# A change to a kernel

A Trainium2 kernel in Tile. Each change is traced through the code before it is run; then its result is given, and at the end why.

## The inputs

From the reference program:

~~~python
D_MODEL = 1024
BATCH = 1
SEQ = 512
DEPTH = 1
GRID_W = 64
CTX_LEN = 256
EPS = 1e-6
GLA_HEADS = 4
GLA_DK = D_MODEL // 2 // GLA_HEADS
GLA_DV = D_MODEL // GLA_HEADS
GLA_QK = GLA_HEADS * GLA_DK
GLA_V = GLA_HEADS * GLA_DV
GLA_RANK = 16
GLA_TAU = 16.0
GLA_CHUNK = 64
SSM_INNER = 2 * D_MODEL
SSM_HEADDIM = 64
SSM_HEADS = SSM_INNER // SSM_HEADDIM
SSM_GROUPS = 4
SSM_HPG = SSM_HEADS // SSM_GROUPS
SSM_STATE = 128
SSM_BC = SSM_GROUPS * SSM_STATE
SSM_CONV = 4
CONV_LEFT = 2
SSM_CONV_DIM = SSM_INNER + 2 * SSM_BC
SSM_CHUNK = 128
D_FF = ((8 * D_MODEL // 3 + 255) // 256) * 256
IN_WIDTHS = (GLA_QK, GLA_QK, GLA_V, GLA_V, GLA_RANK, GLA_RANK,
             SSM_INNER, SSM_INNER, SSM_BC, SSM_BC, SSM_HEADS, SSM_HEADS,
             D_MODEL, D_MODEL)
D_IN = sum(IN_WIDTHS)
_first_inputs = first_inputs
_narrow_inputs = first_inputs
DEPTH_2 = 2
HEAD_DIM = 64
A_GROUPS = 4
A_WIDTH = A_GROUPS * HEAD_DIM
A_CHUNK = 128
B_HEADS = 4
B_WIDTH = B_HEADS * HEAD_DIM
def setup_inputs(seed=0):
    out = dict(first_inputs(seed))
    for name, value in second_inputs(seed + 1).items():
        if name != "x":
            out[name + "_2"] = value
    return out
def setup_inputs(seed=0):
    import zlib
    import numpy as np
    out = dict(_drawn_inputs(seed))
    spreads = {}
    factors = {}
    for name, (base, spread) in spreads.items():
        noise = np.random.default_rng([zlib.crc32(name.encode()), seed]).standard_normal(out[name].shape)
        drawn = base * np.exp(spread * noise) if base else spread * noise
        out[name] = __import__('jax').numpy.asarray(drawn.astype(out[name].dtype))
    for name, factor in factors.items():
        out[name] = (out[name] * factor).astype(out[name].dtype)
    return out
~~~

## The kernel

This version passes the check below. Parts that the changes do not touch are left out, as marked.

~~~python
from contextlib import ExitStack, nullcontext
import numpy as np
import concourse.bass as bass
import concourse.tile as tile
from concourse import mybir
F32 = mybir.dt.float32
F32R = mybir.dt.float32r
BF = mybir.dt.bfloat16
I32 = mybir.dt.int32
AF = mybir.ActivationFunctionType
OP = mybir.AluOpType
PSUM = bass.MemoryType.PSUM
DRAM = bass.MemoryType.DRAM
P = 128
D = 1024
S = 512
CTX = 256
NK = D // P
FF = 2816
NF = FF // P
EPS = 1e-6
# ... lines 22 to 29 left out
def _tok(w, kk, n):
    K, C = w.shape
    return np.ascontiguousarray(
        w.reshape(K // (P * kk), kk, P, C // n, n).transpose(3, 0, 2, 1, 4).reshape(C // n, K // (P * kk), P, kk * n))
# ... lines 34 to 40 left out
        self.at, self.parts, self.n = {}, [], 0
# ... lines 42 to 44 left out
        self.at[name] = (self.n, a.shape[1])
        self.parts.append(a)
        self.n += a.shape[1]
def prep(x):
    A = {}
    g = {k: np.asarray(v) for k, v in x.items()}
    w_in = g["w_in"][0]
    off, at = 0, {}
    for n, w in zip(_NAMES, _WIDTHS):
        at[n] = (off, w)
# ... lines 55 to 70 left out
    A["w_bcx"] = np.stack([_feat(np.concatenate(
        [cols("bm", 128 * i, 128 * i + 128), cols("cm", 128 * i, 128 * i + 128), cols("xs", 512 * i, 512 * i + 512)], 1))
        for i in range(4)])
    A["w_z"] = _tok(cols("z"), 4, 256)
    A["w_ga"] = _feat(cols("ga"))
    A["w_gb"] = _feat(cols("gb"))
    A["w_pa"] = _feat(g["w_pa"][0])
    A["w_pb"] = np.stack([_feat(g["w_pb"][0][1024 * i:1024 * i + 1024]) for i in range(2)])
    A["w_out"] = _tok(g["w_out"][0], 2, 512)
    A["w_g"] = _feat(g["w_gate"][0])
    A["w_u"] = _feat(g["w_up"][0])
    A["w_dn"] = _tok(g["w_down"][0], 2, 512)
    up = np.zeros((32, 2, 512), np.float32)
    up[:16, 0] = g["gla_up_f"][0]
    up[16:, 1] = g["gla_up_b"][0]
    A["up"] = up.reshape(32, 1024)
    A["fnw"] = np.ascontiguousarray(g["final_norm_w"][None])
    A["dsk"] = np.ascontiguousarray(g["d_skip"])
    pk = _Pack()
    c2 = np.stack([_col(g["c"][0]), _col(g["c_ctx"])], 2)
    pk.add("c2", c2.reshape(P, 16))
# ... lines 92 to 100 left out
    pk.add("cw", g["conv_w"][0].T.reshape(24, P, 4).transpose(1, 0, 2).reshape(P, 96))
    pk.add("cb", _col(g["conv_b"][0]))
    pk.add("dtb", _pad(np.concatenate([g["dt_bias_f"][0], g["dt_bias_b"][0]])[:, None], P))
    pk.add("alog", _pad(np.concatenate([g["a_log_f"][0], g["a_log_b"][0]])[:, None], P))
    A["cols"] = np.concatenate(pk.parts, 1)
    for l in range(2):
        w = g["w_in_2"][l]
        qc = w[:, 1536:2048].reshape(D, 8, 64)
# ... lines 109 to 116 stand in the diff
        A[f"w2o{l}"] = _tok(np.concatenate([wo[:512], wo[512:].reshape(2, 4, 64, D).transpose(1, 0, 2, 3).reshape(512, D)]),
                            2, 512)
        A[f"w2u{l}"] = _feat(g["w_up_2"][l])
        A[f"w2d{l}"] = _tok(g["w_down_2"][l], 2, 512)
        A[f"w2a{l}"] = np.ascontiguousarray(g["w_ada_2"][l])
# ... lines 122 to 133 stand in the diff
            A[f"{n}{l}"] = np.ascontiguousarray(g[n + "_2"][l].reshape(1, -1))
        qk = _Pack()
        for n in ("ln1_g", "ln1_b", "ln2_g", "ln2_b"):
            qk.add(n, _col(g[n + "_2"][l]))
        qk.add("fnw", _col(g["final_norm_w"]))
        qk.add("c", _col(g["c_2"][0]))
        qk.add("cw", g["conv_w_2"][l].T.reshape(2 * NF, P, 3).transpose(1, 0, 2).reshape(P, 6 * NF))
        qk.add("cb", _col(g["conv_b_2"][l]))
        qk.add("bs", g["a_bs_2"][l].T)
        for n in "kv":
            p_ = g[f"c_pos_{n}_2"][l].T
            qk.add("pos" + n, np.concatenate([p_, p_], 0))
        A[f"cols{l}"] = np.concatenate(qk.parts, 1)
# ... lines 147 to 150 left out
    ck2.add("DT", np.stack([np.where(df >= 0, np.exp(lgm[h] * np.maximum(df, 0)), 0) for h in range(4)], 1).reshape(P, 512))
    hd = np.arange(2)[None, :] * 2 + (i // 64)[:, None]
    ck2.add("XI", np.exp(lgm[hd][:, :, None] * (i + 1.0)).reshape(P, 256))
    ck2.add("ZE", np.exp(lgm[None, :] * (127.0 - i)[:, None]) / 8)
    ck2.add("GL", np.exp(lgm[hd] * 128.0))
    inv = np.power(np.float32(10000.0), -np.arange(32, dtype=np.float32) / np.float32(32)).astype(np.float32)
    ang = (np.arange(S, dtype=np.float32)[:, None] * inv[None, :]).astype(np.float64)
    for n, f in (("COS", np.cos), ("SIN", np.sin)):
        ck2.add(n, f(ang).reshape(4, P, 32).transpose(1, 0, 2).reshape(P, P))
    cm = np.zeros((S, 32))
    cm[:, :31] = (np.arange(31) * 16 + 31)[None, :] <= np.arange(S)[:, None]
    ck2.add("CM", cm.reshape(4, P, 32).transpose(1, 0, 2).reshape(P, P))
# ... lines 163 to 165 left out
    A["consts2"] = np.concatenate(ck2.parts, 1)
    ck = _Pack()
    ck.add("ident", np.eye(P))
    A["lvm"] = np.concatenate([(i[:, None] // (2 * m) == i[None, :] // (2 * m)) & (i[:, None] // m != i[None, :] // m)
# ... lines 170 to 182 left out
def build(tc, I, out, at, dbg=None, stop=None):
    nc = tc.nc
    V, SC, G, PE = nc.vector, nc.scalar, nc.gpsimd, nc.tensor
    M_, A_, S_ = OP.mult, OP.add, OP.subtract
    es = ExitStack()
    cp = es.enter_context(tc.tile_pool(name="cp", bufs=1))
    wp = es.enter_context(tc.tile_pool(name="wp", bufs=3))
# ... lines 190 to 219 left out
    def T(shape, tag, bufs=1, dt=F32, pool=None):
        return new(pool or pools[-1], shape, dt, tag, bufs)
    def W(tag, bufs=1, n=512, pool=None):
        return T([P, n], tag, bufs, F32, pool)
# ... lines 224 to 230 left out
            self.pool = self.es.enter_context(tc.tile_pool(name=nm("ps"), bufs=1, space=PSUM))
# ... lines 232 to 235 left out
    def PS(tag="sm"):
        return new(banks[-1].pool, [P, 512], F32, tag, banks[-1].tags[tag])
    def act(o, i, f, bias=0.0, scale=1.0, acc=None):
        ins = SC.activation(o, i, f, bias=bias, scale=scale, **({"accum_out": acc} if acc is not None else {}))
        note(o, ins)
        if acc is not None:
            note(acc, ins)
    def copy(o, i, scale=1.0):
        note(o, SC.activation(o, i, AF.Copy, scale=scale))
    def tt(o, a, b, op, e=V):
        note(o, e.tensor_tensor(o, a, b, op=op))
    def ts(o, a, s1, s2, op0, op1=None, e=V):
        if op1 is None:
            note(o, e.tensor_scalar(o, a, s1, None, op0=op0))
        else:
            note(o, e.tensor_scalar(o, a, s1, s2, op0=op0, op1=op1))
    def stt(o, a, s, b, op0, op1, e=V):
        note(o, e.scalar_tensor_tensor(o, a, s, b, op0=op0, op1=op1))
    def mm(o, l, r, st, sp):
        return note(o, PE.matmul(o, l, r, start=st, stop=sp))
    def load(o, i):
        return note(o, nc.sync.dma_start(o, i))
    def memset(o, v):
        return note(o, V.memset(o, v))
# ... lines 260 to 276 left out
    def rsq(a):
        tt(a, a, mhalf.to_broadcast(list(a.shape)), OP.pow, e=G)
    ident = con("ident")
    def tr(o, i):
        p = i.shape[0]
        note(o, PE.transpose(o, i, ident[:p, :p]))
    def wload(src, n=1024):
        raw = new(wp, [P, n], F32, "wr", 3)
        i = load(raw, src)
        if late[0]:
            tc.add_manual_dep(i.ins, late[0], nosync, reason="not before")
        return raw
    late = [None]
    spare = [False]
    def feed(src, n=1024, soon=True, gate=None, e=V):
        with tc.high_priority() if soon else nullcontext():
            raw = wload(src, n)
            if gate is not None:
                r2 = raw.rearrange("p (k c) -> p k c", k=2)
                tt(r2, r2, gate[:, None, :].to_broadcast([P, 2, 512]), M_, e=G)
            hi = new(wp, [P, n], F32R, "wh", 3)
            lo = new(wp, [P, n], F32R, "wl", 3)
            if spare[0]:
                ts(hi, raw, 1.0, None, M_)
                tt(lo, raw, hi.bitcast(F32), S_, e=G)
            else:
                copy(hi, raw)
                tt(lo, raw, hi.bitcast(F32), S_, e=e)
        return hi, lo
# ... lines 306 to 312 stand in the diff
        if pace:
            tc.add_manual_dep(first.ins, pace.pop(0), nosync, reason="pace")
        mm(o, L[0], R[1], False, False)
        mm(o, L[1], R[0], False, sp)
    def tap(n, a):
        if dbg is not None and n in dbg:
            load(dbg[n], a)
    def c4(a, nch=4):
        return a.rearrange("p (c t) -> p c t", c=nch)
    def row_rs(rows, e=EPS):
        n = len(rows)
        ss = T([P, 8], "ss8", 2)
        for t in range(n):
            for j in range(2):
                sq = W("sq")
                act(sq, rows[t][j], AF.Square, acc=ss[:, 2 * t + j:2 * t + j + 1])
        rs = T([P, 4], "rs4", 2)
        v = ss.rearrange("p (t j) -> p t j", j=2)
        tt(rs[:, :n], v[:, :n, 0], v[:, :n, 1], A_)
        ts(rs[:, :n], rs[:, :n], 1.0 / D, e, M_, A_)
        rsq(rs[:, :n])
        return rs
    def row_T(rows, k):
        p = PS()
        for t in range(len(rows)):
            tr(p[:, t * P:(t + 1) * P], rows[t][k // 4][:, (k % 4) * P:(k % 4) * P + P])
        return p
    qp = es.enter_context(tc.tile_pool(name="qp", bufs=1))
    def cond_col(src, bias, cc, k0, plus, tag):
        r = qp.tile([P, NK], F32, name=tag)
        sums = []
# ... lines 344 to 346 left out
        for j in range(2):
            acc = W("cacc", NC[0])
# ... lines 349 to 355 left out
            s2, s3 = T([P, 2, 512], "rsc", 1, BF), T([P, 512], "qx", 1, BF)
# ... lines 357 to 368 left out
    def silu_cols(src, tag):
        c1, th = qp.tile([P, NK], F32, name=tag), qp.tile([P, NK], F32, name=tag + "t")
        act(th, src, AF.Tanh, scale=0.5)
        stt(th, th, 1.0, src, A_, M_)
        ts(c1, th, 0.5, None, M_)
        return [c1[:, k:k + 1] for k in range(NK)]
    def to_row(c, scale, name):
        t = qp.tile([P, NK], F32, name=name)
        ts(t, c, scale, None, M_)
        d = dp.tile([NK, P], F32, name=name + "d")
        load(d.rearrange("k p -> p k"), t)
        return d.rearrange("k p -> (k p)")[None, :].to_broadcast([P, D])
    def row(d, tag, bufs=1):
        r = W(tag, bufs, 1024)
        load(r, d)
# ... lines 384 to 389 left out
    def conditions():
        for l, src, bias, n0, gs in ((-1, I["wa"], I["ba"], 2, 0.5), (0, I["w2a0"], I["b2a0"], 0, 1.0),
                                     (1, I["w2a1"], I["b2a1"], 0, 1.0)):
            for i, n in list(enumerate(("sh1", "sc1", "g1", "sh2", "sc2", "g2")))[n0:]:
                for r in cond_col(src, bias, cc if l < 0 else cc2, 1024 * (i - n0), 1.0 if n[:2] == "sc" else 0.0,
# ... lines 395 to 397 left out
                    yield
    mod = {}
    parts = conditions()
    NC = [2, 2]
    def more(n):
        for _ in range(n):
            next(parts, None)
    hs = ExitStack()
    pe1 = ExitStack()
    ap = es.enter_context(tc.tile_pool(name="ap", bufs=1))
# ... lines 408 to 413 stand in the diff
        hC.append([t[:, :CTX], t[:, CTX:]])
    with phase("start"):
        cs = T([P, NK, 32], "cs")
        memset(cs, 0.0)
        th = T([P, 16], "th")
        act(th, col("c2"), AF.Tanh, scale=0.5)
        stt(th, th, 1.0, col("c2"), A_, M_)
        ts(cs[:, :, :2], th.rearrange("p (k j) -> p k j", j=2), 0.5, None, M_)
        ba1 = T([P, NK], "ba1")
        ts(ba1, col("ba_sc"), 1.0, None, A_)
        rows = {}
        for name, n in (("x", S), ("ctx", CTX)):
            rows[name] = [[W(name, 2 * n // P), W(name, 2 * n // P)] for _ in range(n // P)]
        wa = {}
# ... lines 428 to 448 stand in the diff
            for hf in range(2):
                if b:
# ... lines 451 to 458 stand in the diff
            for i in range(4):
                tr(pada[:, i * P:(i + 1) * P], t[:, i * P:(i + 1) * P])
            m = T([P, 4, 2], "m", 2)
            note(m, V.tensor_reduce(m, pada.rearrange("p (i a j) -> p i j a", i=4, a=4)[:, :, :2], axis=mybir.AxisListType.X,
                                    op=A_))
            ks = slice(2 * b, 2 * b + 2)
            def c2(a):
                return a[:, ks][:, :, None].to_broadcast([P, 2, 2])
# ... lines 467 to 469 left out
            for i in range(2):
                k = 2 * b + i
                p = row_T(rows["x"], k)
# ... lines 473 to 477 left out
                p = row_T(rows["ctx"], k)
                n = W("cT", 2, CTX)
                copy(n, p[:, :CTX])
                t = W("hc", 2, CTX)
                ts(t, n, m[:, 2 + i, 1:2], m[:, i, 1:2], M_, A_)
                ts(hC[k][0], t, 1.0, None, M_)
                tt(hC[k][1], t, hC[k][0].bitcast(F32), S_, e=G)
            for k in (2 * b, 2 * b + 1):
                for n, w in enumerate(first):
                    w = [a[:, k * P:(k + 1) * P] for a in w]
                    for i, j in ((0, 0), (0, 1), (1, 0)):
                        st, sp = k == 0 and i + j == 0, k == NK - 1 and i == 1
                        mm(pl[n], w[i], hT[k][j], st, sp)
                        if n != 1:
                            o = 128 * n
                            mm(pc[:, o:o + CTX], w[i], hC[k][j], st and n == 0, sp and n == 2)
        pc = (pc[:, :CTX], None, pc[:, CTX:])
        for l in range(2):
            load(Cl[l], I[f"cols{l}"])
    cc2 = silu_cols(lcol(0, "c"), "cc2")
    def ftile(src, ctx=False):
        w_ = feed(src)
        pl = PS("acc")
        pc = PS("acc") if ctx else None
        for k in range(NK):
            w = [a[:, k * P:(k + 1) * P] for a in w_]
            for i, j in ((0, 0), (0, 1), (1, 0)):
                st, sp = k == 0 and i + j == 0, k == NK - 1 and i == 1
                mm(pl, w[i], hT[k][j], st, sp)
                if ctx:
                    mm(pc[:, :CTX], w[i], hC[k][j], st, sp)
        return pl, pc
    def ttile(srcs, ctx=False):
        pl = [PS("acc"), PS("acc")]
        pc = PS("acc") if ctx else None
        for u in range(2):
            w_ = feed(srcs[u])
            for t in range(6 if ctx else 4):
                o = (pl[t // 2] if t < 4 else pc)[:, (t % 2) * 256:(t % 2) * 256 + 256]
                for kk in range(4):
                    k = 4 * u + kk
                    h = hT[k] if t < 4 else hC[k]
                    tok = (t if t < 4 else t - 4) * P
# ... lines 521 to 526 stand in the diff
    sp_gb = dp.tile([NK, P, S], F32, name="sp_gb")
    sp_yb = dp.tile([NK, P, S], F32, name="sp_yb")
    NE, NL = 2, 1
    NH = 1
# ... lines 531 to 537 stand in the diff
        act(t, pg, AF.Tanh, scale=0.5)
        load(dst, t)
    def load_T(src):
        r = []
        for k in range(NK):
            t = W("evl", NL, pool=hp)
            load(t, src[k])
            hl = [T([P, S], "act", 25, F32R, ap) for _ in range(2)]
            split(t, hl)
            r.append(hl)
        return r
    def gemm_T(src, rhs, tag="acc"):
        w_ = feed(src)
        p = PS(tag)
        for k in range(NK):
            mm3(p, [a[:, k * P:(k + 1) * P] for a in w_], rhs[k], k == 0, k == NK - 1)
        return p
    def spill(dst, p, tag="evs", bufs=1, scale=1.0):
        t = W(tag, bufs, pool=hp)
        copy(t, p, scale=scale)
        load(dst, t)
    def gla_B(h):
        a = T([P, 2 * (S + CTX)], "ga")
        parts = [(d, ctx, a[:, d * (S + CTX) + ctx * S:d * (S + CTX) + (S + CTX if ctx else S)])
                 for d in range(2) for ctx in (False, True)]
        m = []
# ... lines 564 to 570 stand in the diff
            memset(m[-1][:, :, 0:1], 0.0)
            ts(m[-1][:, :, 1:129], c4(p[:, :n], n // P), bias, 0.0, A_, OP.min)
        act(a, a, AF.Exp, scale=-1.0)
        act(a, a, AF.Ln, bias=1.0)
        for (d, ctx, v), b in zip(parts, m):
            nch = (CTX if ctx else S) // P
            tt(b[:, :, 1:129], b[:, :, 1:129], c4(v, nch), S_)
            f = b.rearrange("p c t -> p (c t)")
            scan(f, rm[:, :nch * 129], f)
        return m[0], m[2], m[1], m[3]
    def gla_dense(h, first=None):
        d = {}
        pq = first[0] if first else ftile(I["w_qk"][h, 0])[0]
        d["q"] = W("q", 2)
        copy(d["q"], pq, scale=float(P) ** -0.5)
        pk, pkc = first[1:] if first else ftile(I["w_qk"][h, 1], ctx=True)
        d["k"] = W("k", 2)
        copy(d["k"], pk)
        d["kc"] = W("kc", 1, CTX)
        copy(d["kc"], pkc[:, :CTX])
        (v0, v1), vc = ttile(I["w_v"][h], ctx=True)
        d["v"], d["vc"] = _Rows(W("v0", 2), W("v1", 2)), _Rows(W("vc"))
        for t, b in zip(d["v"].t + d["vc"].t, (v0, v1, vc)):
            copy(t, b)
        return d
    def gla_gate(h, d):
        rp, _ = ttile(I["w_r"][h])
        d["g"] = _Rows(W("g0"), W("g1"))
        for i in range(2):
            t = d["g"].t[i]
            act(t, rp[i], AF.Tanh, scale=0.5)
            stt(t, t, 1.0, rp[i], A_, M_)
    def gla_scan(h, d):
# ... lines 604 to 649 left out
        for c in range(4):
            sl = slice(c * P, (c + 1) * P)
            mm(p[:, sl], k[:, sl], q[:, sl], True, True)
        copy(att, p, scale=2.0)
        for m in (64, 32, 16, 8, 4, 2, 1):
# ... lines 655 to 674 left out
            for c in range(4):
                sl = slice(c * P, (c + 1) * P)
                mm(p[:, sl], ek[:, sl], eq[:, sl], True, True)
            V.copy_predicated(c4(att), lv[m].bitcast(I32)[:, None, :].to_broadcast([P, 4, P]), c4(p))
# ... lines 679 to 682 left out
        tt(c4(qb), Bb[:, :, 128:129].to_broadcast([P, 4, P]), Bb[:, :, 0:128], S_)
        act(qb, qb, AF.Exp, scale=1 / 16)
        tt(qb, qb, q, M_)
        on = _Rows(W("on0"), W("on1"))
        for hf in range(2):
            po = PS()
            for cc in range(2):
                c = 2 * hf + cc
                sl = slice(c * P, (c + 1) * P)
                o = po[:, cc * 256:(cc + 1) * 256]
                mm(o, att[:, sl], v[c], True, False)
                mm(o, qf[:, sl], Sf[c], False, False)
                mm(o, qb[:, sl], Sb[c], False, True)
            ss = T([P, 2], "ss", 2)
            for cc in range(2):
                sq = W("sq")
                act(sq[:, :256], po[:, cc * 256:(cc + 1) * 256], AF.Square, acc=ss[:, cc:cc + 1])
            ts(ss, ss, 4.0 / 256, 4 * EPS, M_, A_)
            rsq(ss)
            for cc in range(2):
                c = 2 * hf + cc
                stt(on[c], po[:, cc * 256:(cc + 1) * 256], ss[:, cc:cc + 1], d["g"][c], M_, M_)
        for j in range(2):
            pt = PS()
# ... lines 707 to 713 stand in the diff
        ts(nA, nA, -1.0, None, M_)
        e6 = T([R, 6], "e6")
        for n, o, nch in ((S, 0, 4), (CTX, S, 2)):
            raw, bias = lrT[:R, o:o + n], col("dtb")[:R]
            e, u, l, r = [W(*i)[:R, :n] for i in (("ex", 2), ("ex", 2), ("kt", 2), ("kt", 2))]
            act(e, raw, AF.Abs, bias=bias)
            act(e, e, AF.Exp, scale=-1.0)
            ts(u, e, 1.0, None, A_)
            act(l, u, AF.Ln)
            ts(r, u, -1.0, None, A_)
            tt(e, e, r, S_)
# ... lines 725 to 727 left out
            dt = W("att")[:R, :n]
            ts(dt, raw, bias, 0.0, A_, OP.max)
            tt(dt, dt, l, A_)
            a = T([P, 2 * (S + CTX)], "ga")[:R, :nch * 129].rearrange("p (c t) -> p c t", t=129)
            memset(a[:, :, 0:1], 0.0)
            ts(a[:, :, 1:129], c4(dt, nch), nA, None, M_)
            ac = T([P, 4, 129], "B00", 2)[:R, :nch]
            scan(ac.rearrange("p c t -> p (c t)"), rm[:R, :nch * 129], a.rearrange("p c t -> p (c t)"))
            if nch == 4:
                load(sp_A, ac.rearrange("p c t -> p (c t)"))
            act(e6[:, 0 if nch == 4 else 4:4 if nch == 4 else 6], ac[:, :, 128], AF.Exp)
            X, Q, E1, E2 = [c4(W(*t)[:R, :n], nch) for t in (("ek", 3), ("eq", 3), ("on0",), ("on1",))]
            copy(X[0:32], ac[0:32, :, 1:129])
            copy(X[32:64], ac[32:64, :, 0:128])
            tt(Q, ac[:, :, 128:129].to_broadcast([R, nch, P]), X, S_)
            act(E1, X, AF.Exp)
            act(E2, Q, AF.Exp)
            w, it = [c4(W(t, 3)[:R, :n], nch) for t in ("ek", "eq")]
# ... lines 746 to 748 left out
            if nch == 4:
                ts(Q, d3, 1e-37, None, OP.max)
                act(Q, Q, AF.Ln)
                tt(X[0:32], X[0:32], Q[0:32], S_)
# ... lines 753 to 755 left out
                for c2 in range(2):
                    pt = PS()
                    for cc in range(2):
                        for i, a_ in enumerate((X, d3, it, w)):
                            tr(pt[:, (cc * 4 + i) * R:(cc * 4 + i + 1) * R], a_[:, 2 * c2 + cc])
                    copy(TM[:, 2 * c2:2 * c2 + 2].rearrange("p a b c -> p (a b c)"), pt)
            else:
                pt = PS()
                for c in range(2):
                    tr(pt[:, c * R:(c + 1) * R], w[:, c])
                copy(TC.rearrange("p a b -> p (a b)"), pt[:, :2 * R])
        load(sp_e, e6)
        load(EA.rearrange("p a b -> p (a b)"), sp_e.rearrange("a b -> (a b)")[None, :].to_broadcast([P, R * 6]))
        load(dsk, I["dsk"].to_broadcast([P, 32]))
        ts(cwh.rearrange("p a b -> p (a b)"), col("cw"), 0.5, None, M_)
        ts(cbh, col("cb"), 0.5, None, M_)
    sp_A = dp.tile([R, 516], F32, name="sp_A")
    sp_e = dp.tile([R, 6], F32, name="sp_e")
    TM = hp.tile([P, 4, 4, R], F32, name="TM")
    TC = hp.tile([P, 2, R], F32, name="TC")
    EA = hp.tile([P, R, 6], F32, name="EA")
    dsk = hp.tile([P, 32], F32, name="dsk")
    cwh = hp.tile([P, 24, 4], F32, name="cwh")
# ... lines 779 to 788 stand in the diff
        load(rm, I["rm"])
        lv = {m: lvm[:, i] for i, m in enumerate((64, 32, 16, 8, 4, 2, 1))}
        ssd_steps()
        spare[0] = True
        B = gla_B(0)
        gates = iter([(I["w_ga"][j], sp_ga[j]) for j in range(NK)] + [(I["w_gb"][j], sp_gb[j]) for j in range(NG)])
        for h in range(4):
            d = gla_dense(h, (pl[1], pl[2], pc[2]) if h == 0 else None)
            gla_gate(h, d)
            for _ in range(GT0[h]):
# ... lines 799 to 803 left out
            for _ in range(GT1[h]):
# ... lines 805 to 808 left out
    if stop == "gla":
        hs.close()
        pe1.close()
        with phase("tap"):
            for i in range(NK):
                t = W("t")
                load(t, sp_oa[i])
                tap(f"oT{i}h", t)
        es.close()
        return
    def hb(a, n=8):
        return a[:, :, None].to_broadcast([P, n, 64])
# ... lines 821 to 827 stand in the diff
        for tap_, d in ((0, 2), (1, 1), (3, -1)):
            o = av[:, :, d:] if d > 0 else av[:, :, :width + d]
            i = pv[:, :, :width - d] if d > 0 else pv[:, :, -d:]
            stt(o, i, cwh[:, ct, tap_:tap_ + 1], o, M_, A_)
        th = W(tag, bufs)[:, :n]
        act(th, a, AF.Tanh)
        stt(th, th, 1.0, a, A_, M_)
        return th
    def transposed(o, i, nch):
        pt = PS("dtr")
        for c in range(nch):
            tr(pt[:, c * P:(c + 1) * P], i[:, c * P:(c + 1) * P])
        copy(o, c4(pt[:, :nch * P], nch))
    def ssd_dense(g):
        d = {}
        U = I["w_bcx"][g]
        pl, pc = ftile(U[0], ctx=True)
        bm = conv(pl, 16 + g, S, 64, "bm", 1)
        bc = conv(pc[:, :CTX], 16 + g, CTX, CTX)
        d["bt"] = W("bt", 2)
        transposed(c4(d["bt"]), bm, 4)
        btc = W("btc", 1, CTX)
        transposed(c4(btc, 2), bc, 2)
        pl, _ = ftile(U[1])
        d["cm"] = conv(pl, 20 + g, S, 64, "cm", 2)
        pt = PS("dtr")
        for c in range(4):
            sl = slice(c * P, (c + 1) * P)
            mm(pt[:, sl], bm[:, sl], d["cm"][:, sl], True, True)
# ... lines 857 to 860 left out
        for i in range(4):
            pl, pc = ftile(U[2 + i], ctx=True)
            o = slice(i * P, (i + 1) * P)
# ... lines 864 to 866 left out
        for f, (c0, c1), s_ in ((0, (0, 1), d["Sf"]), (1, (1, 0), d["Sb"])):
            rows = slice(32 * f + 8 * g, 32 * f + 8 * g + 8)
# ... lines 869 to 878 left out
    def ssd_z(g, d):
        d["sz"] = T([P, 4, 512], "sz")
        for j in range(2):
            pl, _ = ttile(I["w_z"][2 * g + j])
# ... lines 883 to 887 left out
    def ssd_scan(g, d):
# ... lines 889 to 894 left out
        before = mL.bitcast(I32)[:, None, :].to_broadcast([P, 4, P])
# ... lines 896 to 909 left out
        for c in range(4):
            sl = slice(c * P, (c + 1) * P)
# ... lines 912 to 995 left out
    es.enter_context(psum(acc=2, sm=2, tp=1, o=1, ab=1, o2=1))
# ... lines 997 to 1007 left out
    def con2(n):
        o, w = at[4][n]
        return K2[:, o:o + w]
    def tok(a, t):
        return [b[:, t * P:(t + 1) * P] for b in a]
    def gemm_R(src, lhs, use, tags, toks=(0, 1, 2, 3), gate=None, kept=None):
# ... lines 1014 to 1018 left out
        for n, u in units:
            if n not in b:
                b[n] = [PS(g) for g in tags[n]]
            w_ = again.get((n, u)) or feed(src[n, u], gate=None if gate is None else gate[:, n * 512:(n + 1) * 512])
# ... lines 1023 to 1050 left out
    def fold(g, b, sc, sh):
        s_ = T([P, NK], "fs")
# ... lines 1053 to 1059 left out
    def rms_rows(t, e=EPS):
# ... lines 1061 to 1064 left out
        rs = T([P, 1], "rs1", 2)
# ... lines 1066 to 1069 left out
    def rms_first(t):
        rs = rms_rows(t)
# ... lines 1072 to 1076 left out
    def rms_last(t):
        rs = rms_rows(t)
# ... lines 1079 to 1081 left out
    def ln_stats(t):
# ... lines 1083 to 1087 left out
        rs = T([P, 1], "brs", 2)
# ... lines 1089 to 1091 left out
    def ln_rows(t):
        e = SC if t == 1 else V
        mv, rs = ln_stats(t)
# ... lines 1095 to 1103 left out
    class First:
        def __init__(self, srcs):
            self.srcs = srcs
        def half(self, hh, i):
# ... lines 1108 to 1128 left out
    def boundary(src, lhs, gate, tags, norm, fs, tag, first, after=None, trs=(("sm",), ("tp", "o"))):
        hh = [pair(tag) for _ in range(NK)] if fs else None
        fs = fs and fs()
        kept = {}
        for i in range(2):
# ... lines 1134 to 1139 left out
            rows = [norm(t) for t in (2 * i, 2 * i + 1)]
# ... lines 1141 to 1197 left out
    first = First([I["w_g"][0], I["w_u"][0], I["w_g"][1]])
    hh = boundary(I["w_out"][:, 2:], lambda i: mg[4:], g1, (B1, B0), rms_first,
# ... lines 1200 to 1208 left out
        act(t, pg, AF.Tanh, scale=0.5)
# ... lines 1210 to 1219 left out
    hh = ffn(ffn1, I["w_dn"], add_gated(g2), add_gated(g2), g2, True, rms_last,
# ... lines 1221 to 1226 left out
    def norm64(a, gg, bb):
        st = T([P, 16], "n64", 2)
        b8 = lambda x: x[:, :, None].to_broadcast([P, 8, 64])
        note(st, V.tensor_reduce(st[:, 0:8], g64(a), axis=mybir.AxisListType.X, op=A_))
        ts(st[:, 0:8], st[:, 0:8], 1.0 / 64, None, M_)
        tt(g64(a), g64(a), b8(st[:, 0:8]), S_)
        sq = W("ro")
        tt(sq, a, a, M_, e=G)
        V.tensor_reduce(st[:, 8:16], g64(sq), axis=mybir.AxisListType.X, op=A_)
        ts(st[:, 8:16], st[:, 8:16], 1.0 / 64, LN_EPS, M_, A_)
# ... lines 1237 to 1239 left out
        tt(a2, a2, gg[:, None, :].to_broadcast([P, 2, 256]), M_)
        tt(a2, a2, bb[:, None, :].to_broadcast([P, 2, 256]), A_)
    def ttile2(srcs, hh):
        pl = [PS("acc"), PS("acc")]
        for u in range(2):
            w_ = feed(srcs[u])
            for kk in range(4):
                for t in (0, 2, 1, 3):
                    o = pl[t // 2][:, (t % 2) * 256:(t % 2) * 256 + 256]
                    k = 4 * u + kk
                    mm3(o, [a[:, t * P:(t + 1) * P] for a in hh[k]], [a[:, kk * 256:(kk + 1) * 256] for a in w_],
                        k == 0 and t % 2 == 0, k == NK - 1 and t % 2 == 1)
        return pl
    def layer(l, hh, first):
        w2 = {}
        for n in "kv":
            w2[n] = W("w2" + n, 1, P)
            load(w2[n], I[f"c2{n}{l}"])
        hid, kt = {}, {}
        for i, n in enumerate("kv"):
            kt[n] = f32slot()
            copy(kt[n], first.p[i])
        def compress(n):
            jb = W("row", 3, 1024).rearrange("p (j c) -> p j c", c=32)
            for hf in range(2):
                v = kt[n].rearrange("p (c j) -> p j c", j=16)[:, :, hf:hf + 31]
# ... lines 1266 to 1278 stand in the diff
            tr(ph[:, :P], hr)
            hid[n] = T([P, 32], "hid" + n)
            note(hid[n], V.tensor_reduce(hid[n], ph[:, :P].rearrange("p (a c) -> p c a", a=4), axis=mybir.AxisListType.X, op=A_))
            hb_ = T([P, 1], "hb" + n)
            copy(hb_, hid[n][:, 31:32])
            act(hid[n], hid[n], AF.Gelu_apprx_tanh, bias=hb_)
            yield
        between = [s_ for n in "kv" for s_ in [compress(n)] * 3]
        half = [slice(0, 64), slice(64, 128)]
        qT, kT = [], []
        for i in range(6):
            p = gemm_T(I[f"w2c{l}"][2 + i], hh) if i else first.p[2]
            if i < 4:
                qT.append(f32slot())
                copy(qT[-1], p, scale=-0.125)
            else:
                kh = [T([P, S], "act", 25, F32R, ap) for _ in range(2)]
                kl = T([P, S], "act", 25, F32R, ap)
                for gi in range(2):
                    for o in (gi, 1 - gi):
                        copy(kh[gi][half[o]], p[half[gi]])
                    tt(kl[half[gi]], p[half[gi]], kh[gi][half[gi]].bitcast(F32), S_)
                kT.append((kh, kl))
# ... lines 1302 to 1309 stand in the diff
        mm(p[:, :P], hr, w2["v"], True, True)
        VB = T([P, 2, 4, 64], "VB")
        for gi in range(2):
# ... lines 1313 to 1331 stand in the diff
        steps = []
        behind = None
        for t in range(4):
            y, behind = nsa(l, t, qT, kT, vt, gt, kcT, VB, steps, behind)
            yc.append(y)
        behind()
        for t in range(3):
            y = yc[t].pop()
# ... lines 1340 to 1346 stand in the diff
        for k in range(4):
            p = PS(("ab", "o2")[k % 2])
            for t in range(4):
                o = (t % 2) * 256 + (k % 2) * P
                tr(p[:, t * P:(t + 1) * P], (ya if k < 2 else yb)[t // 2][:, o:o + P])
            y2.append([fslot(F32R) for _ in range(2)])
            split(p, y2[-1])
        g1 = bcast(mod[l, "g1"])
        gemm_R(I[f"w2o{l}"], by_tok(y2), plus_scaled, (B2, B2), gate=g1)
        ycT = lambda i: [lambda t, k=k: tok(yc[t], k) for k in range(4)]
        up = I[f"w2u{l}"]
        first = First([up[0], up[NF], up[1]])
        hh = boundary(I[f"w2o{l}"][:, 2:], ycT, g1, (B1, B0), ln_rows,
                      lambda: fold(lcol(l, "ln1_g"), lcol(l, "ln1_b"), mod[l, "sc2"], mod[l, "sh2"]), "act2", first,
# ... lines 1361 to 1364 left out
        args = lambda j: ffn2(l, first, hh, j), I[f"w2d{l}"], add_scaled(g2), add_gated(g2), g2
        if l == 0:
            nxt = mixer_first(1)
            hh = ffn(*args, True, ln_rows,
                     lambda: fold(lcol(0, "ln2_g"), lcol(0, "ln2_b"), mod[1, "sc1"], mod[1, "sh1"]), "act2", nxt, ln_affine(l, "ln2"))
            return hh, nxt
        rg, rb = [bcast(I[f"ln2_{n}{l}"].to_broadcast([P, D])) for n in "gb"]
        def last_rows(i):
            for t in (2 * i, 2 * i + 1):
                with tc.high_priority():
                    mv, rs = ln_stats(t)
                for n in range(2):
                    c = slice(n * 512, (n + 1) * 512)
                    if i or n:
                        stt(x[t][n], x[t][n], mv[:, 0:1], rg[:, c], S_, M_)
                        stt(x[t][n], x[t][n], rs, rb[:, c], M_, A_)
                    else:
                        mr = T([P, 1], "bmr", 2)
                        ts(mr, mv[:, 0:1], rs, -1.0, M_, M_)
                        act(x[t][n], x[t][n], AF.Identity, bias=mr, scale=rs)
                        tt(x[t][n], x[t][n], rg[:, c], M_, e=G)
                        tt(x[t][n], x[t][n], rb[:, c], A_, e=G)
                    load(out[t * P:(t + 1) * P, c], x[t][n])
        ffn(*args, False, last_rows, None, None, None)
    def nsa(l, t, qT, kT, vt, gt, kcT, VB, steps, behind):
        half = [slice(0, 64), slice(64, 128)]
        sl = slice(t * P, (t + 1) * P)
        qs = T([P, 1024], "row", 3, F32R).rearrange("p (h t) -> p h t", h=8)
        for r in range(4):
            for gi in range(2):
                hi = qs[half[gi], 4 * gi + r]
                copy(hi, qT[r][half[gi], sl])
                tt(qs[half[1 - gi], 4 * gi + r], qT[r][half[gi], sl], hi.bitcast(F32), S_)
# ... lines 1398 to 1404 stand in the diff
            es_ = {}
            for r in (r0, r0 + 1):
                for gi in range(2):
                    h = 4 * gi + r
                    p = PS()
                    kh, kl = kT[br]
                    s = mm(p[:, :n], qs[:, h], kh[gi][:, :n], True, False)
                    mm(p[:, :n], qs[half[gi], h], kl[half[gi], :n], False, True)
                    steps.append(s.ins.name)
                    mx = T([P, 1], "smx", 3)
                    m = V.tensor_tensor_reduce(p[:, :n], p[:, :n], con2("NU")[:, S - n:], 1.0, 3e38, A_, OP.min, mx)
                    note(p, m)
                    note(mx, m)
                    e = es_[gi, r] = f32slot()
                    act(e[:, :n], p[:, :n], AF.Exp, bias=mx, scale=-1.0, acc=den[:, 1 + br, h:h + 1])
            w4 = g4(wgt[:, 1 + br], r0)
            recip(w4, g4(den[:, 1 + br], r0))
            tt(w4, w4, g4(wb[:, 1 + br], r0), M_)
            for (gi, r), e in es_.items():
                h = 4 * gi + r
# ... lines 1425 to 1427 left out
                else:
                    tt(e[:, :n], e[:, :n], w.to_broadcast([P, n]), M_, e=G)
            return br, r0, es_
        def values(br, r0, es_):
            for c in range(t + 1):
                p2 = PS(("tp", "sm")[c % 2])
                for gi in range(2):
                    for r in range(2):
                        tr(p2[:, (2 * gi + r) * P:(2 * gi + r + 1) * P], es_[gi, r0 + r][:, c * P:(c + 1) * P])
                eT = f32slot()
                copy(eT, p2)
                for gi in range(2):
                    o = br * P + 64 * gi
                    mm(po[half[gi], r0 * P:r0 * P + 256], vt[c][:, o:o + 64], eT[:, gi * 256:gi * 256 + 256], False,
                       br == 1 and r0 == 2 and c == t)
# ... lines 1443 to 1454 stand in the diff
            mx = T([P, 8], "cmx", 2)
            note(mx, V.tensor_reduce(mx, v3, axis=mybir.AxisListType.X, op=OP.max))
            tt(v3, v3, mx[:, :, None].to_broadcast([P, 8, 32]), S_)
            act(s3, s3, AF.Exp)
            note(den, V.tensor_reduce(den[:, 0], v3, axis=mybir.AxisListType.X, op=A_))
            recip(wgt[:, 0], den[:, 0])
            tt(wgt[:, 0], wgt[:, 0], wb[:, 0], M_)
            tt(v3, v3, cm, M_)
            tt(v3, v3, wgt[:, 0][:, :, None].to_broadcast([P, 8, 32]), M_)
            p = PS("tp")
            for gi in range(2):
                tr(p[:, gi * P:(gi + 1) * P], s3[:, gi * P:(gi + 1) * P])
            pT = W("cpT", 1, 256)
            copy(pT, p[:, :256])
            for r in range(4):
                for gi in range(2):
                    mm(po[half[gi], r * P:(r + 1) * P], VB[:, gi, r], pT[:, gi * P:(gi + 1) * P], r == 0, False)
        y = []
        w_ = weights(0, 0)
# ... lines 1474 to 1477 left out
        for br, r0 in ((0, 2), (1, 0), (1, 2)):
            v_, w_ = w_, weights(br, r0)
            values(*v_)
        def rest():
            values(*w_)
# ... lines 1483 to 1485 left out
            else:
                y.extend(T([P, S], "act", 25, F32R, ap) for _ in range(2))
                split(po, y)
        return y, rest
    def mixer_ab(l, hh):
# ... lines 1491 to 1518 left out
        def turned(p, b):
            t1, t2, ro = W("gx", 2), W("gx", 2), W("ro")
            for o, n in ((t1, "COS"), (t2, "SIN")):
                k = con2(n)[:, b * 64:b * 64 + 64].rearrange("p (t i) -> p t i", t=2)
                v3 = lambda a: a.rearrange("p (t h i) -> p t h i", t=2, i=32)
# ... lines 1524 to 1533 left out
        kT, kz, qT = [_Rows(fslot(), fslot()) for _ in range(3)]
# ... lines 1535 to 1614 left out
    for l in range(2):
# ... lines 1616 to 1619 left out
        if r:
            hh, nxt = r
    pools.pop()
    es.close()
def kernel(**inputs):
    import concourse.bacc as _bacc
    from concourse.bass_utils import run_bass_kernel_spmd as _run
    arrays, at = prep(inputs)
    nc = _bacc.Bacc("TRN2", target_bir_lowering=False, num_devices=1)
    feeds, I = {}, {}
    for name, a in arrays.items():
        feeds[f"in_{name}_dram"] = a
        I[name] = nc.dram_tensor(f"in_{name}_dram", a.shape, mybir.dt.from_np(a.dtype), kind="ExternalInput").ap()
# ... lines 1633 to 1637 left out
~~~

## The check

Each version is built for the chip and then run in the instruction-level simulator with its race detector on. The run must end, and the outputs must be finite and agree with the reference within bounds. A version can fail by a data race, a semaphore race, a deadlock, NaN or inf, wrong values, a read of memory that it has not written, or a refusal by the build. The simulator fills memory that was never written with NaN and refuses most reads of bytes that still belong to an earlier tile. Tile gives a tile its slot at its first write; tiles of one tag take their slots in the order in which the code first writes them, while other ready work may be reordered; a deadlock over slots is found when the kernel is built.

## Change 1, to the kernel above

~~~diff
--- before.py
+++ after.py
@@ -109,8 +109,7 @@
         qc = np.concatenate([qc[:, [i, 4 + i]].reshape(D, P) for i in range(4)], 1)
         kcm, vcm, ksl, vsl, kwn, vwn = [w[:, 2048 + P * i:2048 + P * i + P] for i in range(6)]
         A[f"w2c{l}"] = _feat(np.concatenate([kcm, vcm, qc, ksl, kwn], 1))
-        A[f"w2v{l}"] = _tok(np.concatenate([vsl, vwn], 1), 4, 256)[0]
-        A[f"w2g{l}"] = _tok(np.concatenate([w[:, 2816:], np.zeros((D, 8), np.float32)], 1), 8, 32)[0, 0]
+        A[f"w2v{l}"] = _tok(np.concatenate([vsl, vwn, w[:, 2816:]], 1), 2, 280)[0]
         A[f"w2ab{l}"] = _tok(np.concatenate([w[:, 256:512], w[:, :256], w[:, 768:1024], w[:, 512:768], w[:, 1024:1536]], 1),
                              4, 256)
         wo = g["w_out_2"][l]
@@ -122,12 +121,10 @@
         A[f"b2a{l}"] = np.ascontiguousarray(g["b_ada_2"][l][None])
         for n in "kv":
             w1 = g[f"c_w1_{n}_2"][l].reshape(32, 64, 64)
-            bd = np.zeros((2, 64, 32, 2, 64), np.float32)
             w2 = np.zeros((2, 64, 2, 64), np.float32)
             for i in range(2):
-                bd[i, :, :, i] = w1.transpose(1, 0, 2)
                 w2[i, :, i] = g[f"c_w2_{n}_2"][l]
-            A[f"c1{n}{l}"] = np.ascontiguousarray(bd.reshape(P, 4, 1024).transpose(1, 0, 2))
+            A[f"c1{n}{l}"] = np.ascontiguousarray(np.stack([w1.transpose(1, 0, 2)] * 2).reshape(P, 2, 1024).transpose(1, 0, 2))
             A[f"c2{n}{l}"] = w2.reshape(P, P)
         A[f"ws{l}"] = np.ascontiguousarray(g["a_ws_2"][l].transpose(2, 0, 1).reshape(P, 512))
         for n in ("a_ln_g", "a_ln_b", "b_gn_g", "b_gn_b", "ln1_g", "ln1_b", "ln2_g", "ln2_b"):
@@ -306,7 +303,7 @@
     def split(src, hl):
         copy(hl[0], src)
         tt(hl[1], src, hl[0].bitcast(F32), S_)
-    PACE = (3, 3, 4, 4)
+    PACE = (3, 3, 3, 3, 5, 4, 4, 1)
     pace = []
     def mm3(o, L, R, st, sp):
         first = mm(o, L[0], R[0], st, False)
@@ -408,6 +405,7 @@
     pe1.enter_context(psum(acc=4, dtr=1, sm=3))
     hp = hs.enter_context(tc.tile_pool(name="hp", bufs=1))
     hT = [[T([P, S], "act", 25, F32R, ap) for i in range(2)] for k in range(NK)]
+    RT = 1
     hC = []
     for k in range(NK):
         t = T([P, S], "act", 25, F32R, ap)
@@ -428,21 +426,22 @@
         def wa_load(b, hf):
             wa[b, hf] = W("wa", 3, 2048)
             late[0] = load(wa[b, hf], I["wa1"][b, hf]).ins.name
+        wa_load(0, 0)
+        wa_load(0, 1)
         for name, n in (("x", S), ("ctx", CTX)):
             for t in range(n // P):
                 for i in range(2):
                     load(rows[name][t][i], I[name][t * P:(t + 1) * P, i * 512:(i + 1) * 512])
             if name == "x":
                 load(KC, I["consts"])
-                wa_load(0, 0)
-        wa_load(0, 1)
-        first = []
+                first = [feed(s_, soon=False) for s_ in (I["w_lr"], I["w_qk"][0, 0], I["w_qk"][0, 1])]
         for name, n in (("x", S), ("ctx", CTX)):
-            rw = rows[name]
-            rs = row_rs(rw)
-            for t in range(n // P):
-                for j in range(2):
-                    ts(rw[t][j], rw[t][j], rs[:, t:t + 1], None, M_)
+            for t in range(0, n // P, RT):
+                rw = rows[name][t:t + RT]
+                rs = row_rs(rw)
+                for i in range(RT):
+                    for j in range(2):
+                        ts(rw[i][j], rw[i][j], rs[:, i:i + 1], None, M_)
         pl, pc = [PS("acc") for _ in range(3)], PS("acc")
         for b in range(4):
             pr = PS("dtr")
@@ -451,8 +450,6 @@
                     wa_load(b, hf)
                 for kk in range(4):
                     mm(pr[32 * kk:32 * kk + 32], cs[:, 4 * hf + kk], wa[b, hf][:, kk * 512:kk * 512 + 512], hf == 0, hf == 1)
-            if not b:
-                first = [feed(s_, soon=False) for s_ in (I["w_lr"], I["w_qk"][0, 0], I["w_qk"][0, 1])]
             t = W("ar", 2)
             copy(t, pr)
             pada = PS()
@@ -521,6 +518,7 @@
                     mm3(o, [a[:, tok:tok + P] for a in h], [a[:, kk * 256:(kk + 1) * 256] for a in w_],
                         k == 0 and t % 2 == 0, k == NK - 1 and t % 2 == 1)
         return pl, pc
+    R = 64
     sp_oa = dp.tile([NK, P, S], F32, name="sp_oa")
     sp_ob = dp.tile([2 * NK, P, S], F32, name="sp_ob")
     sp_ga = dp.tile([NK, P, S], F32, name="sp_ga")
@@ -531,7 +529,7 @@
     NG = 7
     MS = (1, 2, 2, 2)
     GT0 = (0, 0, 0, 0)
-    GT1 = (0, 1, 2, 0)
+    GT1 = (2, 2, 2, 0)
     def gate_tile(src, dst):
         pg, _ = ftile(src)
         t = W("evd", NE, pool=hp)
@@ -564,7 +562,7 @@
         for d, ctx, v in parts:
             n = CTX if ctx else S
             p = PS()
-            mm(p[:, :n], up[64:96, d, h * P:(h + 1) * P], lrT[64:96, S:] if ctx else lrT[64:96, :S], True, True)
+            mm(p[:, :n], up[:, d, h * P:(h + 1) * P], low[:, S:] if ctx else low[:, :S], True, True)
             bias = col("gbb" if d else "gbf", h, h + 1)
             act(v, p[:, :n], AF.Abs, bias=bias)
             m.append(T([P, n // P, 129], f"B{d}{int(ctx)}", 2))
@@ -707,7 +705,6 @@
             for c in range(4):
                 tr(pt[:, c * P:(c + 1) * P], on[c][:, j * P:(j + 1) * P])
             spill(sp_oa[2 * h + j], pt, scale=col("gnw", j, j + 1))
-    R = 64
     def ssd_steps():
         nA = T([R, 1], "nA")
         act(nA, col("alog")[:R], AF.Exp)
@@ -779,10 +776,23 @@
     cbh = hp.tile([P, 24], F32, name="cbh")
     with phase("gla"):
         lrT = T([P, S + CTX], "lrT")
-        copy(lrT[:96, :S], pl[0][:96, :])
-        copy(lrT[:96, S:], pc[0][:96])
-        up = T([P, 2, 512], "up")
-        load(up[64:96].rearrange("p a b -> p (a b)"), I["up"])
+        copy(lrT[:R, :S], pl[0][:R, :])
+        copy(lrT[:R, S:], pc[0][:R])
+        q4 = [slice(32 * i, 32 * i + 32) for i in range(4)]
+        up = T([P, 2, 512], "up", 1, F32R)
+        u2 = up.rearrange("p a b -> p (a b)")
+        raw = T([P, 2 * (S + CTX)], "ga")[:32, :1024]
+        load(raw, I["up"])
+        for i in (0, 1):
+            copy(u2[q4[i]], raw)
+        for i in (2, 3):
+            tt(u2[q4[i]], raw, u2[q4[0]].bitcast(F32), S_, e=G)
+        low = T([P, S + CTX], "low", 1, F32R)
+        for o, src in ((low[:, :S], pl[0]), (low[:, S:], pc[0][:, :CTX])):
+            for i in (2, 0):
+                copy(o[q4[i]], src[q4[2]])
+            for i in (1, 3):
+                tt(o[q4[i]], src[q4[2]], o[q4[2]].bitcast(F32), S_)
         lvm = T([P, 7, P], "lvm")
         load(lvm.rearrange("p a b -> p (a b)"), I["lvm"])
         rm = T([P, 516], "rm")
@@ -821,7 +831,7 @@
     def h8(a):
         return a.rearrange("p (h w) -> p h w", w=64)
     def conv(p, ct, n, width, tag="th", bufs=2):
-        a = W("cv", 2)[:, :n]
+        a = W("cv", 2, pool=hp)[:, :n]
         act(a, p, AF.Identity, bias=cbh[:, ct:ct + 1], scale=cwh[:, ct, 2:3])
         av = a.rearrange("p (r w) -> p r w", w=width)
         pv = p.rearrange("p (r w) -> p r w", w=width)
@@ -1266,13 +1276,15 @@
                 ts(jb[:, 16 * hf:16 * hf + 16, 0:31], v, 1.0, None, M_)
             ts(jb[:, :, 31:32], lcol(l, "pos" + n)[:, :, None], 1.0, None, M_)
             ph = PS("o")
-            for q in range(4):
+            for q in range(2):
                 w1 = wload(I[f"c1{n}{l}"][q])
-                for j in range(8):
+                for j in range(16):
                     o = j % 4 * 32
-                    mm(ph[o:o + 32, :P], jb[:, 8 * q + j], w1[:, j * P:(j + 1) * P], q == 0 and j < 4, q == 3 and j >= 4)
-                if q % 2:
-                    yield
+                    for gi in range(2):
+                        c = slice(gi * 64, gi * 64 + 64)
+                        mm(ph[o:o + 32, c], jb[c, 16 * q + j], w1[c, j * 64:(j + 1) * 64], q == 0 and j < 4 and gi == 0,
+                           q == 1 and j >= 12 and gi == 1)
+                yield
             hr = W("cs", 1, 256)[:, :P]
             copy(hr, ph[:, :P])
             ph = PS("o")
@@ -1302,8 +1314,10 @@
             next(between[i])
         p = PS("o")
         mm(p[:, :32], w2["k"], hid["k"], True, True)
-        kcT = T([P, 32], "kcT")
-        copy(kcT, p[:, :32], scale=-1.0)
+        kcT = T([P, 64], "kcT")
+        memset(kcT, 0.0)
+        for gi in range(2):
+            copy(kcT[half[gi], gi * 32:gi * 32 + 32], p[half[gi], :32], scale=-1.0)
         hr = W("cs", 1, 256)[:, :P]
         ts(hr.rearrange("p (r c) -> p r c", r=4), hid["v"][:, None, :].to_broadcast([P, 4, 32]), 1.0, None, M_)
         p = PS("o")
@@ -1313,19 +1327,18 @@
             tt(VB[:, gi], p[:, None, gi * 64:gi * 64 + 64].to_broadcast([P, 4, 64]),
                con2("BM")[:, :, None].to_broadcast([P, 4, 64]), M_)
         vt = _Rows(f32slot(), f32slot())
-        for t, p in zip(vt.t, ttile2(I[f"w2v{l}"], hh)):
-            copy(t, p)
-        w_ = feed(I[f"w2g{l}"], 256)
-        p = PS("acc")
-        for k in range(NK):
-            mm3(p[:32], [a[:, k * 32:k * 32 + 32] for a in w_], hh[k], k == 0, k == NK - 1)
-        gf = W("gx", 2)
-        copy(gf[:32], p[:32])
-        p = PS("acc")
-        for t in range(4):
-            tr(p[:, t * 32:t * 32 + 32], gf[:32, t * P:(t + 1) * P])
-        gt = T([P, 4, 32], "gt")
-        act(gt.rearrange("p a b -> p (a b)"), p[:, :P], AF.Tanh, scale=0.5)
+        gt = T([P, 4, 24], "gt")
+        pl = [PS(g) for g in ("acc", "acc", "sm", "sm")]
+        for u in range(4):
+            w_ = feed(I[f"w2v{l}"][u], 560)
+            for kk in range(2):
+                for t in range(4):
+                    k = 2 * u + kk
+                    mm3(pl[t][:, :280], [a[:, t * P:(t + 1) * P] for a in hh[k]], [a[:, kk * 280:kk * 280 + 280] for a in w_],
+                        k == 0, k == NK - 1)
+        for t, p in enumerate(pl):
+            act(gt[:, t], p[:, 256:280], AF.Tanh, scale=0.5)
+            copy(vt[t], p[:, :256])
         ts(gt, gt, 1.0, 0.5, A_, M_)
         yc = []
         ab = mixer_ab(l, hh)
@@ -1340,7 +1353,7 @@
             yc[t].extend(T([P, S], "act", 25, F32R, ap) for _ in range(2))
             copy(yc[t][0], y)
             tt(yc[t][1], y, yc[t][0].bitcast(F32), S_, e=G)
-        pace.extend(s for i, s in enumerate(steps) for _ in range(PACE[i // 16]))
+        pace.extend(s for i, s in enumerate(steps) for _ in range(PACE[i // 8]))
         *_, (ya, yb) = ab
         pace.clear()
         y2 = []
@@ -1398,7 +1411,7 @@
         cm = con2("CM")[:, t * 32:t * 32 + 32][:, None, :].to_broadcast([P, 8, 32])
         den = T([P, 3, 8], "den", 2)
         wgt = T([P, 3, 8], "wgt", 2)
-        wb = gt[:, t, :24].rearrange("p (h b) -> p b h", b=3)
+        wb = gt[:, t].rearrange("p (h b) -> p b h", b=3)
         n = (t + 1) * P
         g4 = lambda a, r: a.rearrange("p (g r) -> p g r", g=2)[:, :, r:r + 2]
         def weights(br, r0):
@@ -1443,12 +1456,11 @@
         def compressed():
             s3 = W("cs", 1, 256)
             v3 = s3.rearrange("p (h c) -> p h c", c=32)
-            ps = [PS(), PS()]
+            p = PS()
             for r in range(4):
-                for gi in range(2):
-                    mm(ps[gi][:, 32 * r:32 * r + 32], qT[r][half[gi], sl], kcT[half[gi], :], True, True)
-            for gi in range(2):
-                tt(v3[:, 4 * gi:4 * gi + 4], ps[gi][:, :P].rearrange("p (h c) -> p h c", c=32), cm[:, :4], M_)
+                mm(p[:, 64 * r:64 * r + 64], qT[r][:, sl], kcT, True, True)
+            tt(s3.rearrange("p (g r c) -> p r g c", g=2, c=32), p[:, :256].rearrange("p (r g c) -> p r g c", r=4, c=32),
+               con2("CM")[:, t * 32:t * 32 + 32][:, None, None, :].to_broadcast([P, 4, 2, 32]), M_)
             ng = T([P, 32], "cng", 1)
             ts(ng, con2("CM")[:, t * 32:t * 32 + 32], 1.0, 1e30, S_, M_)
             tt(v3, v3, ng[:, None, :].to_broadcast([P, 8, 32]), A_)
~~~

### Trace

1. Hunks in order.
- prep: `w2v` now holds vsl, vwn and the gate columns, `_tok(..., 2, 280)`; `w2g` is gone.
- prep: `c1{n}` loses the block diagonal; shape [2, 128, 1024].
- `PACE` has 8 entries; the index becomes `i // 8`.
- `RT = 1`; `wa_load(0,0)`, `wa_load(0,1)` and the three `first` feeds move earlier; `row_rs` runs per row tile (tags ss8, rs4, wr, wh, wl, wa).
- `R = 64` moves up; `GT1` changes.
- `gla_B`: K=128 matmul on `up` and `low`.
- Phase gla: `lrT` cut to 64 rows; new F32R `up` and `low`, `raw` under tag ga.
- `conv`: tag cv moves to pool `hp`.
- `compress`: 2 x 16 x 2 matmuls of K=64 into `ph`.
- `kcT` becomes [P, 64], block diagonal.
- v and gate share `pl` (acc, acc, sm, sm); `gt` is [P, 4, 24]; `wb` follows.
- `compressed`: one K=128 matmul per r.

2. Does the start phase deadlock or read too early? Three feeds take wr, wh, wl slots 0 to 2 of 3; each `raw` is freed by `copy(hi, raw)` and `tt(lo, ...)`, which need only the load. The manual edge goes to `late[0]`, now the `wa[0,1]` load, traced before the feeds, so it points backward. With `RT = 1`, `row_rs` writes `ss[:, 0:2]` and reads `v[:, :1, 0]`, `v[:, :1, 1]`, the same two columns; `rs[:, 0:1]` is written before `ts` uses it. `first` is set under `name == "x"`, ahead of its use.

3. Phase gla, GpSimd split of `up`. `copy(u2[q4[i]], raw)` writes quadrants 0 and 1 from partitions 0 to 31. `tt(u2[q4[i]], raw, u2[q4[0]]..., e=G)` has both inputs at partition 0, both in SBUF, output at 64 and 96. The inputs agree in start partition; whether GpSimd may write at a shifted partition, the Trainium skill does not say, so a refusal here stays possible. `raw` takes the single ga slot; its readers depend only on its load, so it is released before `ssd_steps` first writes its own ga tile.

4. Split of `low`. `copy(o[q4[2]], src[q4[2]])` writes hi before `tt(o[q4[i]], src[q4[2]], o[q4[2]]...)` reads it. One input is PSUM, one SBUF, both starting at 64, on VectorE: one PSUM tensor input only. Quadrant products in `gla_B`: hi·hi, hi·lo, lo·hi, lo·lo, which sum to the full product. All 128 partitions of both operands are written, columns 0 to 767 of `low`. Both are F32R, output from partition 0.

5. `GT1` draws 6 of the 8 + 7 gates instead of 3. Where the remaining 9 are drained is left out. Growth of phase gla is `low`, 3072 bytes a partition; cv in `hp` adds 4096 bytes over a longer life. The totals cannot be formed from the printed lines.

6. `PACE`: `steps` gets 4 entries per `weights` call, 4 calls per t, 4 values of t: 64, so `i // 8` reaches 7, the last of 8 entries. The old sum was 16 x 14 = 224; the new one is 8 x 26 = 208. `if pace:` and `pace.clear()` cover a short or long list.

7. v and gate. Old `w2g` padded 8 zero columns to 32, so `w[:, 2816:]` has 24; 256 + 24 = 280. `_tok` gives [1, 4, 128, 560], matching `feed(..., 560)`, within the 1024 already allocated. The four `pl` tiles are four banks, tags acc=2 and sm=2; each has one start at k=0, 280 columns ≤ 512. `act` and `copy` both read on ScalarE. `gt[:, t]` is 24 wide, 8 x 3 for `wb`.

8. `kcT` and `compressed`. The memset covers all 64 columns, then group gi fills rows `half[gi]`, columns 32gi to 32gi+31. Output column 64r + 32g + c is head (g, r), and the view `p (g r c) -> p r g c` puts it at h = 4g + r, as before. Each matmul is `True, True` on its own columns with K=128.

9. `compress`, operands. `w1[c, j*64:(j+1)*64]` with j=15 ends at 1024; `jb[c, 16*q + j]` reaches 31. Partition gi·64 + d holds w1[j, d, :], so the products equal the old block-diagonal ones. Yields: two in the q loop plus the last, 3 as `[compress(n)] * 3` expects.

10. `compress`, flags, q=0. j=0, gi=0: partitions 0 to 31, columns 0 to 63, start. j=0, gi=1: partitions 0 to 31, columns 64 to 127, no start. The Trainium skill, "PSUM — Partial Sum Buffer", states that a start clears the bits over the bank in the written quadrant, so gi=1 overwrites. j=1 to 3 repeat this in quadrants 1 to 3; j=4 onward accumulate; q=1, j=12 to 15, gi=1 carry the stop. If the writes land in order the sums are right.

11. `compress`, row tiles. Are the two gi matmuls ordered against each other? gi=0 reads `jb[0:64]`, `w1[0:64]`: row tile at 0. gi=1 reads `jb[64:128]`, `w1[64:128]`: row tile at 64. Both write `ph[o:o + 32, ...]`, the one bank of tag o and the same quadrant, back to back on TensorE. The same page states that different row tiles may not access one bank at once, that software must synchronise them, and that two writes from different row tiles of one tiling mode into one bank and quadrant raise the collision error. Tile gives two TensorE instructions queue order only, which does not cover row tiles. No manual dependency or wait stands between them. The Trainium skill, "TensorE: Matmul & The Clock Gate", states that matmuls on distinct row groups run concurrently, starting a few ns apart. The old loop used K=128 throughout, and the old `compressed` gave its two K=64 halves separate tiles `ps = [PS(), PS()]`. In `values` the pair `po[half[gi], ...]` has K=128 and different quadrants, a different case. So the new loop holds an unordered bank conflict, first at l=0, n="k", q=0, j=0.

12. Weighing. A refusal at build would come first: the shifted GpSimd write of step 3 or space in step 5, neither shown by the printed lines. The conflict of step 11 follows from printed lines and occurs on every schedule, since the pair is adjacent in every j. The values would otherwise agree. The forecast is a PSUM bank conflict at `mm(ph[o:o + 32, c], jb[c, 16 * q + j], ...)` between gi=0 and gi=1.

Verdict before the run: it fails with a data race (chance of passing: 20 in 100).

### Result

The version failed with a data race.

~~~text
PsumBankConflict: PSUM bank conflict (core 0): PE WRITE(o_2417_13228) and the earlier PE WRITE(o_2417_13228) both use PSUM bank 5, partitions 0-31, and nothing orders them: the earlier instruction is PE instruction #7444 and engine PE is only synchronized with PE instructions through #7416. PSUM collision: two Tensor Engine matmuls from different row tiles (stationary operands at SBUF partitions 0 and 64, tiling mode 64x32) write the same PSUM bank quadrant (partitions 0-31 and 0-31) without ordering. The PE array runs different row tiles of one tiling mode concurrently; on trn2 this is NRT error 1004 (PSUM_COLLISION) at 4 or more fp32 columns per matmul and silently wrong sums at 1-2 columns.
Prior Instruction I-13231 :  PE Matmult wait:S[DVE_49]>=1415 out=[dt.float32@o_2417_13228_set:[[512, 32], [1, 64]]] in=[dt.float32@wr_2418_13229_set:[[1024, 64], [1, 64]], dt.float32@row_2416_13224_set:[[1024, 64], [1, 32]]] start_tensor_calc=True stop_tensor_calc=False tile_size=(64, 32) tile_position=(0, 0) 
Current Instruction I-13232 :  PE Matmult out=[dt.float32@o_2417_13228_set+64:[[512, 32], [1, 64]]] in=[dt.float32@wr_2418_13229_set+65536:[[1024, 64], [1, 64]], dt.float32@row_2416_13224_set+65536:[[1024, 64], [1, 32]]] start_tensor_calc=False stop_tensor_calc=False tile_size=(64, 32) tile_position=(64, 0) 
~~~

## Trying a fix

Step 11 found it: I-13231 and I-13232 are gi=0 and gi=1 of the `ph` matmul, from row tiles 0 and 64, both in bank 5, partitions 0-31. Each row tile needs its own bank; `tp` is idle between the printed `gemm_T` calls.

~~~diff
--- before.py
+++ after.py
@@ -1276,5 +1276,5 @@
                 ts(jb[:, 16 * hf:16 * hf + 16, 0:31], v, 1.0, None, M_)
             ts(jb[:, :, 31:32], lcol(l, "pos" + n)[:, :, None], 1.0, None, M_)
-            ph = PS("o")
+            ph = [PS("o"), PS("tp")]
             for q in range(2):
                 w1 = wload(I[f"c1{n}{l}"][q])
@@ -1283,9 +1283,10 @@
                     for gi in range(2):
                         c = slice(gi * 64, gi * 64 + 64)
-                        mm(ph[o:o + 32, c], jb[c, 16 * q + j], w1[c, j * 64:(j + 1) * 64], q == 0 and j < 4 and gi == 0,
-                           q == 1 and j >= 12 and gi == 1)
+                        mm(ph[gi][o:o + 32, c], jb[c, 16 * q + j], w1[c, j * 64:(j + 1) * 64], q == 0 and j < 4,
+                           q == 1 and j >= 12)
                 yield
             hr = W("cs", 1, 256)[:, :P]
-            copy(hr, ph[:, :P])
+            for gi in range(2):
+                copy(hr[:, gi * 64:gi * 64 + 64], ph[gi][:, gi * 64:gi * 64 + 64])
             ph = PS("o")
             tr(ph[:, :P], hr)
~~~

Each bank now receives only one row tile, and each has its own start in all four quadrants and its own stop. The two copies cover the 128 columns of `hr`. The bank total stays at 8. The risk is a `tp` holder in left-out lines, since the second tile lives across two yields, or a later fault in the gate, `compressed` or `PACE` lines that the run had not reached. Both seem modest. Chance of passing: 83 in 100.

The patched version passed the check.

The run confirms that separate banks for the two row tiles remove the conflict, and that nothing later in the kernel then fails; the patched version was not run on a chip. The patch cures the fault and keeps the K=64 matmuls. It gives up the shared bank: `tp` is held across two yields, and `hr` takes two copies. "Each row tile needs its own bank" is too strict, since explicit ordering would also serve.

## Why change 1 failed

The rule that decides the case stands in the Trainium skill, "PSUM — Partial Sum Buffer": different row tiles may not access one bank at once, and software must order them. Disjoint columns do not help. The old loop read `jb[:, 8 * q + j]` over all 128 partitions, so it had one row tile.

A chip would be harmed too: 64 fp32 columns per matmul exceed the 4 from which page and message report error 1004 (not run on a chip).

The trace in hindsight. Step 11 decided it, and it holds. The build accepted the kernel, which settles for this check the doubts of step 3 (GpSimd writing at partitions 64 and 96) and step 5 (space). The patched version keeps those lines; the shifted GpSimd write is not run on a chip. Step 5 rested on left-out lines for the remaining 9 gates and for the space totals, and said so. Steps 2 and 3 are inexact where they say that the readers of `raw` depend only on its load: each `tt` also reads what a `copy` from `raw` wrote. That copy reads the same load, so no cycle over the slot of `raw` follows and the conclusions of both steps stand.

To carry over. When matmuls of one tiling mode come from different row tiles, for example after a K=128 matmul is split into matmuls whose operands start at different partitions, check that no two row tiles write one PSUM bank and quadrant without being ordered; disjoint columns of one bank do not suffice. Give each new bank its own start flag in every quadrant that it accumulates in.
